# A change to a kernel

A Trainium2 kernel in raw Bass for eight cores. Each change is traced through the code before it is run; then its result is given, and at the end why.

## The inputs

From the reference program:

~~~python
D_MODEL = 1024
BATCH = 8
SEQ = 2048
DEPTH = 1
N_MEM = 256
CONV_DIM = 512
CONV_WIDTH = 31
N_HEADS = 8
N_KV_HEADS = 2
HEAD_DIM = 64
WINDOW = 128
BLOCK = 128
N_MEM_HEADS = 4
MEM_HEAD_DIM = 128
N_BUCKETS = 32
MAX_DISTANCE = 128
N_BRANCHES = 3
D_FF = int(math.ceil(8 * D_MODEL / 3 / 256)) * 256
DEEPNORM_ALPHA = (2 * DEPTH) ** 0.25
DEEPNORM_BETA = (8 * DEPTH) ** -0.25
LN_EPS = 1e-5
NEG_INF = -1e30
ATTN_Q_DIM = N_HEADS * HEAD_DIM
KV_DIM = N_KV_HEADS * HEAD_DIM
MEM_DIM = N_MEM_HEADS * MEM_HEAD_DIM
IN_WIDTHS = (2 * CONV_DIM, ATTN_Q_DIM, KV_DIM, KV_DIM, MEM_DIM, N_BRANCHES * D_MODEL)
IN_DIM = sum(IN_WIDTHS)
kernel_name = "hybrid_conv_window_gqa_memory_encoder"
def setup_inputs(seed: int = 0) -> dict:
    key = jax.random.key(seed)
    ks = jax.random.split(key, 24)
    f32 = jnp.float32
    L = DEPTH
    def nrm(k, shape, scale):
        return jax.random.normal(k, shape, f32) * scale
    beta = DEEPNORM_BETA
    return {
        "x": nrm(ks[0], (BATCH, SEQ, D_MODEL), 1.0),
        "mem": nrm(ks[1], (BATCH, N_MEM, D_MODEL), 1.0),
        "rel_bias": nrm(ks[2], (N_BUCKETS, N_HEADS), 0.5),
        "w_in": nrm(ks[3], (L, D_MODEL, IN_DIM), D_MODEL ** -0.5),
        "b_gate": nrm(ks[4], (L, N_BRANCHES * D_MODEL), 0.1),
        "conv_dw_w": nrm(ks[5], (L, CONV_WIDTH, CONV_DIM), CONV_WIDTH ** -0.5),
        "conv_dw_b": nrm(ks[6], (L, CONV_DIM), 0.02),
        "conv_ln_g": 1.0 + nrm(ks[7], (L, CONV_DIM), 0.02),
        "conv_ln_b": nrm(ks[8], (L, CONV_DIM), 0.02),
        "w_conv_out": nrm(ks[9], (L, CONV_DIM, D_MODEL), beta * CONV_DIM ** -0.5),
        "attn_sink": nrm(ks[10], (L, N_HEADS), 0.5),
        "w_attn_out": nrm(ks[11], (L, ATTN_Q_DIM, D_MODEL), beta * ATTN_Q_DIM ** -0.5),
        "w_mem_kv": nrm(ks[12], (L, D_MODEL, 2 * MEM_DIM), D_MODEL ** -0.5),
        "w_mem_out": nrm(ks[13], (L, MEM_DIM, D_MODEL), beta * MEM_DIM ** -0.5),
        "w_o": nrm(ks[14], (L, D_MODEL, D_MODEL), beta * D_MODEL ** -0.5),
        "ln1_g": 1.0 + nrm(ks[15], (L, D_MODEL), 0.02),
        "ln1_b": nrm(ks[16], (L, D_MODEL), 0.02),
        "w_ffn_in": nrm(ks[17], (L, D_MODEL, 2 * D_FF), D_MODEL ** -0.5),
        "w_ffn_out": nrm(ks[18], (L, D_FF, D_MODEL), beta * D_FF ** -0.5),
        "ln2_g": 1.0 + nrm(ks[19], (L, D_MODEL), 0.02),
        "ln2_b": nrm(ks[20], (L, D_MODEL), 0.02),
    }
~~~

## The kernel

This version passes the check below. Parts that the changes do not touch are left out, as marked.

~~~python
import math
import numpy as np
import concourse.bass as bass
import concourse.mybir as mybir
from concourse.bass_utils import run_bass_kernel_spmd
F32 = mybir.dt.float32
BF16 = mybir.dt.bfloat16
ALU = mybir.AluOpType
AF = mybir.ActivationFunctionType
D = 1024
T = 2048
NMEM = 256
# ... lines 13 to 29 left out
class Eng:
    def __init__(self, nc, eng, name, plan):
        self.nc, self.eng, self.name = nc, eng, name
# ... lines 33 to 39 left out
    def wait(self, deps):
        for tok in _flat(deps):
            if tok[0] == "E":
                _, src, v = tok
# ... lines 44 to 48 left out
                if self.plan is not None:
                    self.eng.wait_ge(src.sem, src.vmap[v])
            else:
# ... lines 52 to 55 left out
                self.eng.wait_ge(sem, val)
                self.seen[k] = val
    def run(self, fn, deps=(), inc=True):
        self.wait(deps)
        ins = fn()
        if inc:
            self.v += 1
            if self.plan is None or self.v in self.plan[self.name]:
                ins.then_inc(self.sem, 1)
                self.real += 1
                self.vmap[self.v] = self.real
            return ("E", self, self.v)
        return None
# ... lines 69 to 85 left out
def _build(plan):
    nc = bass.Bass("TRN2", target_bir_lowering=False)
    def din(name, shape):
        return nc.dram_tensor(name, list(shape), F32, kind="ExternalInput").ap()
    x_d = din("x", [T, D])
# ... lines 91 to 105 left out
    w_out_d = din("w_out", [128, 4, 3, 4, 256])
    w_o_d = din("w_o", [128, 8, D])
    w_f1_d = din("w_f1", [22, 128, 4, 4, 128])
    w_f2_d = din("w_f2", [128, 22, D])
    ln1_d = din("ln1", [2, D])
    ln2_d = din("ln2", [2, D])
    out_d = nc.dram_tensor("out", [T, D], F32, kind="ExternalOutput").ap()
# ... lines 113 to 119 stand in the diff
    dve = Eng(nc, nc.vector, "dve", plan)
    pool = Eng(nc, nc.gpsimd, "pool", plan)
    sp = Eng(nc, nc.sync, "sp", plan)
    engines = [pe, act, dve, pool, sp]
    _slot_n = [0]
    def new_slot(name="s"):
        _slot_n[0] += 1
        return Slot(nc, f"{name}{_slot_n[0]}")
    def dma(e, out, in_, slot, deps=()):
        e.wait(deps)
        e.eng.dma_start(out=out, in_=in_).then_inc(slot.sem, 16)
        slot.count += 16
        return slot.tok()
    ARENA = nc.alloc_sbuf_tensor("arena", [128, int(203.75 * KB) // 2], BF16)
    def V(kb, shape, dt=BF16, p0=0):
        esz = 2 if dt == BF16 else 4
        n = 1
        for s in shape[1:]:
            n *= s
        off = int(round(kb * KB))
        a = ARENA[p0:p0 + shape[0], off // 2: off // 2 + (n * esz) // 2]
        if dt != BF16:
            a = a.bitcast(dt)
        if len(shape) >= 3:
            names = "abcdefg"[:len(shape) - 1]
            pat = "p (" + " ".join(names) + ") -> p " + " ".join(names)
            a = a.rearrange(pat, **{nm: shape[i + 1] for i, nm in enumerate(names[:-1])})
        return a
# ... lines 148 to 156 left out
    stt = nc.alloc_sbuf_tensor("stt", [128, 4, 4], F32)
    mvt = nc.alloc_sbuf_tensor("mvt", [128, 4, 4], F32)
    hsum = nc.alloc_sbuf_tensor("hsum", [128, 2, 16], F32)
# ... lines 160 to 164 left out
    ps = nc.alloc_psum_tensor("ps", [128, 8, 512], F32)
    psb = ps[:].bitcast(BF16)
    class Banks:
# ... lines 168 to 182 left out
        def alloc(self, n=1):
            if self.split:
                return self._take((self.pairs if n == 2 else self.singles).pop(0), n)
            if n == 2 and self.ptr % 2:
                self.ptr = (self.ptr + 1) % 8
            b = self.ptr
            self.ptr = (self.ptr + n) % 8
            return self._take(b, n)
        def release(self, b, tok, n=1):
            for i in range(n):
                self.free[b + i].append(tok)
                self.busy[b + i] = False
            if self.split:
                (self.pairs if n == 2 else self.singles).append(b)
# ... lines 197 to 199 left out
    banks = Banks()
    def bank2(b):
        return ps[:, b:b + 2, :].rearrange("p a b -> p (a b)")
    def mm(out, lhsT, rhs, start, stop, deps=(), inc=False, onto=False):
        return pe.run(lambda: nc.tensor.matmul(out, lhsT, rhs, start=start, stop=stop, skip_group_check=onto), deps, inc)
# ... lines 205 to 209 left out
    UW = T + 48
# ... lines 211 to 248 left out
    def load(out, in_, deps=(), e=None, name="ld"):
        return dma(e or pool, out, in_, new_slot(name), deps)
    t_glu, t_xt = {}, [[None] * 2 for _ in range(4)]
    def load_glu(c, half=None):
# ... lines 253 to 265 left out
    t_identf = pool.run(lambda: nc.gpsimd.affine_select(
        out=ident_f[:], in_=ident_f[:], pattern=[[-1, 128]], compare_op=ALU.not_equal,
        fill=1.0, base=0, channel_multiplier=1), [t_idz])
# ... lines 269 to 310 left out
    def group8(lhs, rhs, k, deps, out=None):
        b, dd = banks.alloc(1)
        for kc in range(8):
# ... lines 314 to 321 left out
        b, tk = group8(lambda kc: wglu[:, c, 1, kc, :], lambda kc: xT[:, k, kc, :], k, [t_glu[c, 1]])
# ... lines 323 to 330 left out
        b, tk = group8(lambda kc: wglu[:, c, 0, kc, :], lambda kc: xT[:, k, kc, :], k, [t_glu[c, 0]])
# ... lines 332 to 340 left out
        b, tk = group8(lambda kc: wq[:, kc, h * 128:(h + 1) * 128], lambda kc: xT[:, k, kc, :], k, [t_wq])
# ... lines 342 to 344 left out
        b, tk = group8(lambda kc: wkv[:, kc, 0:128], lambda kc: xT[:, k, kc, :], k, [t_wkv])
        t_k[k] = evac(kT[:, k * 512:(k + 1) * 512], ps[:, b, :], [tk])
        banks.release(b, t_k[k])
    def p_v(k):
        b, dd = banks.alloc(1)
# ... lines 350 to 357 left out
        b, tk = group8(lambda kc: wqm[:, kc, h * 128:(h + 1) * 128], lambda kc: xT[:, k, kc, :], k, [t_wqm])
# ... lines 359 to 362 left out
    def p_mk(h):
        b, dd = banks.alloc(1)
        for kc in range(8):
# ... lines 366 to 369 left out
    def p_mv(mc):
        b, dd = banks.alloc(1)
        for kc in range(8):
# ... lines 373 to 383 left out
        for _ in range(3):
# ... lines 385 to 390 left out
    def setup_bias():
        b, dd = banks.alloc(1)
# ... lines 393 to 404 left out
    def setup_rev():
        for kb in range(3):
            src = bass.AP(Brev.tensor, Brev[:, 0, kb * 128 + 127:kb * 128 + 128].offset,
# ... lines 408 to 430 left out
    def uq_issue(i):
        k, c = cunits[i]
        r3 = i % 3
        deps = [uq_free[r3], btab["st"], btab["cw"]] + [ud_tok[kk, c] for kk in range(max(k - 1, 0), min(k + 2, 4))]
        for r in range(4):
            lo = 32 + 512 * k - 15 + r
            src = bass.AP(u_d, c * UW + lo, [[4 * UW, 32], [32 * 4 * UW, 4], [1, 540]])
# ... lines 438 to 440 left out
    def conv_steps(k):
        steps = []
        S = {}
        def conv_c(c):
            i = 4 * k + c
            assert len(t_mv) == 2
            b, dd = banks.alloc(1)
            for jg in range(8):
                for j in range(4):
                    tk = mm(ps[32 * j:32 * j + 32, b, :], cw[:, c, j * 8 + jg, :], UQr[i % 3][:, j, 4 * jg:4 * jg + 512],
                            jg == 0, jg == 7, [dd, btab["cw"], uq_tok[i]] if jg == 0 and j == 0 else (),
                            inc=(jg == 7 and j == 3))
# ... lines 453 to 462 left out
        def stats():
            b, dd = banks.alloc(1)
# ... lines 465 to 475 left out
            t1 = dve.run(lambda: nc.vector.tensor_scalar(
                out=mv[:, 0:4], in0=ps[:, b, 0:4], scalar1=1.0 / 512, scalar2=None, op0=ALU.mult), [t_b, cst["sp"]])
            t2 = dve.run(lambda: nc.vector.tensor_scalar(
                out=ex, in0=ps[:, b, 4:8], scalar1=1.0 / 512, scalar2=LN_EPS, op0=ALU.mult, op1=ALU.add), [t_b])
            banks.release(b, t2)
            t3 = dve.run(lambda: nc.vector.tensor_tensor(out=tmp, in0=mv[:, 0:4], in1=mv[:, 0:4], op=ALU.mult), [t1])
            S["v"] = dve.run(lambda: nc.vector.tensor_tensor(out=ex, in0=ex, in1=tmp, op=ALU.subtract), [t2, t3])
        def split():
# ... lines 484 to 487 left out
            for i in range(3):
                o = sp3[:].rearrange("p b (s i) -> p i s b", s=2)[:, i]
                src = v if i == 0 else r
# ... lines 491 to 495 left out
        def tr():
            b, dd = banks.alloc(1)
# ... lines 498 to 503 left out
        def bcast():
            b, dd = banks.alloc(2)
# ... lines 506 to 551 left out
    def w_S(n, kb):
# ... lines 553 to 555 left out
        b, dd = banks.alloc(2)
# ... lines 557 to 566 left out
        def mult():
# ... lines 568 to 571 left out
    def w_V(n):
        res = wst["S", n]
        assert otm_free[n % 2] is not None
        b, dd = banks.alloc(2)
        for g in range(2):
            for h in range(4):
                for i, (kblk, rp, t_b) in enumerate(res):
                    tk = mm(ps[:, b + g, h * 128: h * 128 + 65], PTw[rp][:, g, h * 128:(h + 1) * 128],
                            vaug[:, kblk, g, :], i == 0, i == len(res) - 1,
                            [t_b, dd, t_v[kblk // 4], t_vones] if g + h == 0 else (),
                            inc=(g == 1 and h == 3 and i == len(res) - 1))
# ... lines 583 to 599 left out
    def w_T(n):
        b, dd = banks.alloc(1)
        r = n % 2
        t_o = wst.pop(("V", n))
        of = otm[r].rearrange("p a b c -> p (a b c)")
# ... lines 605 to 609 left out
        src = psb[:, b, 0:512].rearrange("p (a b) -> p a b", a=4)
        t_oT[n] = dve.run(lambda: nc.vector.tensor_copy(qT[:, :, n * 128:(n + 1) * 128], src), [t_tr])
        banks.release(b, t_oT[n])
    def w_steps(n):
        def s0():
            w_S(n, 0)
        def s1():
# ... lines 617 to 631 left out
    def m_S(u):
        tt, h = munits[u]
        r = u % 2
        b, dd = banks.alloc(2)
# ... lines 636 to 641 left out
    def m_V(u):
        tt, h = munits[u]
        r = u % 2
        t_e = mst.pop(("S", u))
        assert om_free[r] is not None
        b, dd = banks.alloc(2)
        for tbl in range(4):
            for mc in range(2):
                tk = mm(ps[:, b + tbl // 2, (tbl % 2) * 256:(tbl % 2) * 256 + 129],
                        PTm[r][:, mc, tbl * 128:(tbl + 1) * 128], vm129[:, mc, h, :], mc == 0, mc == 1,
                        [t_e, dd, t_mv[0], t_mv[1], t_vm1] if (tbl == 0 and mc == 0) else (), inc=(tbl == 3 and mc == 1))
        PTm_free[r] = [tk]
        dn = mdn[:, r, :]
        base = ps[:, b, 0:1].offset
        pstr = ps[:].ap[0][0]
        pst = ps[:, b:b + 2, :].tensor
        den = bass.AP(pst, base + 128, [[pstr, 128], [512, 2], [256, 2]])
        num = bass.AP(pst, base, [[pstr, 128], [512, 2], [256, 2], [1, 128]])
        t_rc = dve.run(lambda: nc.vector.reciprocal(dn[:, 0:4].rearrange("p (a b) -> p a b", a=2), den), [tk])
        rd_b = bass.AP(mdn, dn[:, 0:1].offset, [[mdn[:].ap[0][0], 128], [2, 2], [1, 2], [0, 128]])
        t_o = dve.run(lambda: nc.vector.tensor_tensor(
            out=omtm[r].rearrange("p (a b) c -> p a b c", a=2), in0=num, in1=rd_b, op=ALU.mult), [t_rc, om_free[r]])
        banks.release(b, t_o, 2)
        mst["V", u] = t_o
        om_free[r] = None
    def m_T(u):
        tt, h = munits[u]
        r = u % 2
        t_o = mst.pop(("V", u))
        b, dd = banks.alloc(1)
        for tbl in range(4):
            t_tr = pe.run(lambda: nc.tensor.transpose(
                psb[:, b, tbl * 128:(tbl + 1) * 128], omtm[r][:, tbl, :], ident_bf[:]),
                [t_o, dd, t_ident] if tbl == 0 else (), inc=(tbl == 3))
        om_free[r] = [t_tr]
        t_omT[u] = evac(qmT[:, h, tt * 512:(tt + 1) * 512], psb[:, b, 0:512], [t_tr])
        banks.release(b, t_omT[u])
# ... lines 679 to 686 left out
        return ([(1.0, s)] if u < 16 else []) + ([(1.0, v)] if u else [])
    merged = [V(54, [128, 2, T]), V(116.5, [128, 2, T]), V(124.5, [128, 2, T]), V(132.5, [128, 2, T])]
    wgs = [V(32, [128, 3, 8, 256]), V(175.75, [128, 3, 8, 256])]
    wos = [V(48, [128, 3, 4, 256]), V(187.75, [128, 3, 4, 256])]
    gb = [V(44 + 2 * i, [128, 512], F32) for i in range(2)] + [V(62 + 2 * i, [128, 512], F32) for i in range(3)]
    gb_free = [[] for _ in range(5)]
# ... lines 693 to 700 stand in the diff
        for b in range(3):
            t_wg[dp, b] = load(wgs[r][:, b], w_g_d[:, dp, b], deps)
    def load_wos(dp, deps):
        t_wo_[dp] = load(wos[dp % 2], w_out_d[:, dp], deps)
    def cache_w1(n):
        j0 = w1c["j"]
        w1c["j"] = min(22, j0 + n)
# ... lines 708 to 738 stand in the diff
        bk, tk = group8(lambda kc: wg[:, b, kc, dci * 128:(dci + 1) * 128], lambda kc: xT[:, tt, kc, :], tt, [t_wg[dp, b]])
        r = c_state["i"] % 5
        c_state["i"] += 1
        t = act.run(lambda: nc.scalar.activation(
            gb[r], ps[:, bk, :], AF.Tanh, bias=bgate[:, b * 8 + dc:b * 8 + dc + 1], scale=0.5), [tk, gb_free[r], t_bg])
        banks.release(bk, t)
        c_state[b] = (r, t)
    def c_out(dp, tt, dci, b):
        wo = wos[dp % 2]
        if b == 0:
            src = lambda kc: U0[:, kc, 512 * tt:512 * tt + 512]
            dep = [t_sT[tt, c] for c in range(4)]
        elif b == 1:
            src = lambda kc: qT[:, kc, 512 * tt:512 * tt + 512]
            dep = [t_oT[n] for n in range(4 * tt, 4 * tt + 4)]
        else:
            src = lambda kc: qmT[:, kc, 512 * tt:512 * tt + 512]
            dep = [t_omT[u] for u in range(4 * tt, 4 * tt + 4)]
        bk, dd = banks.alloc(1)
        for kc in range(4):
            tk = mm(ps[:, bk, :], wo[:, b, kc, dci * 128:(dci + 1) * 128], src(kc), kc == 0, kc == 3,
                    [dd, t_wo_[dp], dep] if kc == 0 else (), inc=(kc == 3))
        r, t = c_state[b]
        t_y = dve.run(lambda: nc.vector.scalar_tensor_tensor(
            out=gb[r], in0=gb[r], scalar=1.0, in1=ps[:, bk, :], op0=ALU.add, op1=ALU.mult), [tk, t])
        banks.release(bk, t_y)
        c_state["y", b] = t_y
        c_state["last"] = tk
        if b == 1:
            r0 = c_state[0][0]
            c_state["s"] = pool.run(lambda: nc.gpsimd.tensor_tensor(out=gb[r0], in0=gb[r0], in1=gb[r], op=ALU.add),
                                    [c_state["y", 0], t_y])
            gb_free[r] = [c_state["s"]]
        elif b == 2:
            r0 = c_state[0][0]
            t_mg[dp, tt, dci] = pool.run(lambda: nc.gpsimd.tensor_tensor(
                out=merged[dp][:, dci, tt * 512:(tt + 1) * 512], in0=gb[r0], in1=gb[r], op=ALU.add), [c_state["s"], t_y])
            gb_free[r0] = [t_mg[dp, tt, dci]]
            gb_free[r] = [t_mg[dp, tt, dci]]
    def c_main(dp, tt):
        out = []
        for dci in range(2):
            for b in range(3):
                out.append((1.7, lambda dci=dci, b=b: c_gate(dp, tt, dci, b)))
                out.append((0.85, lambda dci=dci, b=b: c_out(dp, tt, dci, b)))
        return out
    def in_order(order, **queues):
        queues = {k: [it for it in q if it[1] is not None] for k, q in queues.items()}
        at = dict.fromkeys(queues, 0)
        for ch in order:
            queues[ch][at[ch]][1]()
# ... lines 790 to 801 stand in the diff
        return [(1.7, lambda h=h: p_q(k, h)) for h in range(4)]
    def kv_list(k):
        return [(1.7, lambda: p_k(k)), (1.7, lambda: p_v(k))]
    def qm_list(k):
        return [(1.7, lambda h=h: p_qm(k, h)) for h in range(4)]
    def run(fn):
        return (0.0, fn)
    def cat(ls):
        return [x for l in ls for x in l]
    W = [w_steps(n) for n in range(17)]
    M = [m_steps(u) for u in range(17)]
    CV = [conv_steps(k) for k in range(4)]
    straight(g_list(0, [0]))
    setup_bias()
    t_wq = load(wq, w_q_d)
    t_wkv = load(wkv, w_kv_d)
    t_wqm = load(wqm, w_qm_d)
    t_memt = load(memT, memt_d)
    t_wmk = [load(wmk[:, i], w_mkv_d[:, i]) for i in range(2)]
    load_xt(2)
    load_xt(3)
    straight(g_list(0, [1]) + [run(setup_cw)] + g_list(1, [0, 1]) +
# ... lines 824 to 826 left out
    straight(q_list(0) + [run(setup_rev)] + kv_list(0) + q_list(1) + kv_list(1))
    mkv = [(0.9, lambda h=h: p_mk(h)) for h in range(4)] + [(1.7, lambda mc=mc: p_mv(mc)) for mc in range(2)]
    wg_slot = [new_slot("wga") for _ in range(3)]
    wos_slot = new_slot("wosa")
    def wg_drip(b, i):
        def go():
            assert (3, 3) in t_u
            t_wg[0, b] = dma(pool, wgs[0][:, b, 2 * i:2 * i + 2], w_g_d[:, 0, b, 2 * i:2 * i + 2], wg_slot[b], [pe.tok()])
        return (1.0, go, lambda: (3, 3) in t_u)
    def wos_drip(b):
        def go():
            assert (3, 3) in t_q
            t_wo_[0] = dma(pool, wos[0][:, b], w_out_d[:, 0, b], wos_slot, [pe.tok()])
        return (2.0, go, lambda: (3, 3) in t_q)
# ... lines 841 to 847 stand in the diff
             u=[(0.3, lambda u=u: m_T(u)) for u in range(16)], c=cat(CV), g=[wg_drip(b, i) for b in range(3) for i in range(4)],
             o=[wos_drip(b) for b in range(3)], b=[(1.0, load_b)], k=[(1.0, lambda: cache_w1(1))] * 8)
    while due:
        tick()
    banks.merge()
# ... lines 853 to 880 stand in the diff
    e_state = {}
# ... lines 882 to 913 stand in the diff
        return act.run(lambda: nc.scalar.activation(junk, buf, AF.Square, accum_out=st[:, 1:2]), deps)
    def ln_tiny(t_st, k, sum_ap, ei):
        st = stt[:, k % 4, :]
        mv = mvt[:, k % 4, :]
        t1 = dve.run(lambda: nc.vector.tensor_scalar(
            out=mv[:, 0:1], in0=sum_ap, scalar1=1.0 / D, scalar2=None, op0=ALU.mult), [t_st])
        t2 = dve.run(lambda: nc.vector.scalar_tensor_tensor(
            out=mv[:, 1:2], in0=mv[:, 0:1], scalar=mv[:, 0:1], in1=eps_t[:, ei:ei + 1],
            op0=ALU.mult, op1=ALU.subtract), [t1, t_eps])
        return dve.run(lambda: nc.vector.scalar_tensor_tensor(
            out=mv[:, 1:2], in0=st[:, 1:2], scalar=1.0 / D, in1=mv[:, 1:2], op0=ALU.mult, op1=ALU.subtract), [t2])
    def ln_rstd(t3, k, out):
        return pool.run(lambda: nc.gpsimd.tensor_tensor(
            out=out, in0=mvt[:, k % 4, 1:2], in1=eps_t[:, 2:3], op=ALU.pow), [t3, t_eps])
    def ln_center(buf, tab, k, deps):
        return dve.run(lambda: nc.vector.scalar_tensor_tensor(
            out=buf, in0=buf, scalar=mvt[:, k % 4, 0:1], in1=tab, op0=ALU.subtract, op1=ALU.mult), deps)
    def ln_scale(buf, dst, rs, tab, deps):
        return dve.run(lambda: nc.vector.scalar_tensor_tensor(
            out=dst, in0=buf, scalar=rs, in1=tab, op0=ALU.mult, op1=ALU.add), deps)
    def ln_scale_ap(buf, mid, dst, rs, tab, deps):
        t = act.run(lambda: nc.scalar.activation(mid, buf, AF.Identity, scale=rs), deps)
        return pool.run(lambda: nc.gpsimd.tensor_tensor(out=dst, in0=mid, in1=tab, op=ALU.add), [t])
    d_state = {}
    t_x1T = [None] * 16
    def d_mm(tb):
        bO, dO = banks.alloc(2)
        for half in range(2):
            for kc in range(8):
                tk = mm(ps[:, bO + half, :], merged[kc // 2][:, kc % 2, tb * 128:(tb + 1) * 128],
                        w_o_sb[:, kc, half * 512:(half + 1) * 512], kc == 0, kc == 7,
                        [dO, t_wo] + [t_mg[dp, tb // 4, i] for dp in range(4) for i in range(2)]
                        if (half == 0 and kc == 0) else (), inc=(half == 1 and kc == 7))
# ... lines 947 to 972 stand in the diff
        if on_dve:
            t_ln = ln_scale(xb, x1b[r], rs, b1, deps)
        else:
            t_ln = ln_scale_ap(xb, Z[tb % 2], x1b[r], rs, b1, deps)
            z_free[tb % 2] = t_ln
# ... lines 978 to 985 stand in the diff
        bT, dT = banks.alloc(1)
        for kc in range(8):
            t_tr = pe.run(lambda: nc.tensor.transpose(
                psb[:, bT, kc * 128:(kc + 1) * 128], x1b[r][:, kc * 128:(kc + 1) * 128], ident_bf[:]),
                [t_cb, dT] if kc == 0 else (), inc=(kc == 7))
        x1b_free[r] = [t_tr]
        d_state["tr", tb] = (bT, t_tr)
    def d_Tev(tb):
        bT, t_tr = d_state.pop(("tr", tb))
        t_x1T[tb] = act.run(lambda: nc.scalar.copy(
            x1T[:, tb // 8, (tb // 4) % 2, :, (tb % 4) * 128:(tb % 4 + 1) * 128], psb[:, bT, :].rearrange("p (a b) -> p a b", a=8)), [t_tr])
        banks.release(bT, t_x1T[tb])
    s_out = [new_slot("out") for _ in range(3)]
    hb_slot = [new_slot("hb") for _ in range(3)]
    hb_free = [[], [], []]
    hb_tok = {}
    def e_start():
        e_state["dep"] = pe.tok()
# ... lines 1004 to 1123 stand in the diff
            accum_out=hsum[:, 1, tb:tb + 1]), [tk, hb_x[tb]])
        banks.release(bO, t_h, 2)
        t_st2 = ln_stats(xb, [t_h], tb)
        t3 = ln_tiny(t_st2, tb, hsum[:, 1, tb:tb + 1], 0)
        t_rs2 = ln_rstd(t3, tb, rs16[:, 16 + tb:17 + tb])
        t_y = ln_center(xb, ln2t[0], tb, [t3, e_state["ln2"]])
        t_ln = ln_scale(xb, xb, rs16[:, 16 + tb:17 + tb], ln2t[1], [t_rs2, t_y])
        hb_free[r] = [dma(sp, out_d[tb * 128:(tb + 1) * 128, :], xb, s_out[r], [t_ln])]
        load_hb(tb + 3)
    hb_x = {}
    def hb_prep(tb):
        if tb < 16:
            hb_x[tb] = ln_scale_ap(HB[tb % 3], HB[tb % 3], HB[tb % 3], rs16[:, tb:tb + 1], ln1t[:, 1, :], [hb_tok[tb], d_state["rs", tb]])
    chain = {"k": -2}
    def d_chain(last):
        k = chain["k"]
        chain["k"] += 1
        if 0 <= k - 2 < 16:
            d_Tpe(k - 2)
        if k + 2 < 16:
            d_S(k + 2)
# ... lines 1145 to 1182 stand in the diff
                load_hb(tb)
            hb_prep(0)
        for tb in range(8 * P, 8 * P + 8):
            if tb % 8 < 7:
                hb_prep(tb + 1)
            f2_block(tb)
# ... lines 1189 to 1195 stand in the diff
    half, max_exact = 16, 8
    base = np.where(rel > 0, half, 0)
    n = np.abs(rel)
    nf = np.maximum(n, 1).astype(np.float32)
    large = max_exact + (np.log(nf / np.float32(max_exact)) / np.float32(math.log(128 / max_exact))
                         * np.float32(half - max_exact)).astype(np.int32)
    large = np.minimum(large, half - 1)
    return base + np.where(n < max_exact, n, large)
def _consts():
    j = np.arange(512)
    rel = j - 255
    valid = (np.abs(rel) <= 128) & (j < 511)
    bucket = _t5_bucket_np(rel.astype(np.int32))
    onehot = np.zeros((32, 512), np.float32)
    onehot[bucket[valid], j[valid]] = 1.0
    relvalid = valid.astype(np.float32)[None, :]
    return onehot, relvalid
def prepare_inputs(inputs):
    f = lambda a: np.ascontiguousarray(np.asarray(a, dtype=np.float32))
    onehot, relvalid = _consts()
    w_in = np.asarray(inputs["w_in"][0], np.float32)
    w_glu = w_in[:, :1024].reshape(8, 128, 2, 4, 128).transpose(1, 3, 2, 0, 4)
    w_q = w_in[:, 1024:1536].reshape(8, 128, 2, 4, 64).transpose(1, 0, 3, 2, 4).reshape(128, 8, 512)
    w_kv = w_in[:, 1536:1792].reshape(8, 128, 256).transpose(1, 0, 2)
    w_qm = w_in[:, 1792:2304].reshape(8, 128, 512).transpose(1, 0, 2)
    w_g = w_in[:, 2304:].reshape(8, 128, 3, 4, 256).transpose(1, 3, 2, 0, 4)
    outs = np.stack([np.asarray(inputs[k][0], np.float32) for k in ("w_conv_out", "w_attn_out", "w_mem_out")], 0)
    w_out = outs.reshape(3, 4, 128, 4, 256).transpose(2, 3, 0, 1, 4)
# ... lines 1224 to 1230 stand in the diff
    dwp = np.concatenate([dww, np.zeros((1, 512), np.float32)], 0)
    dwsc = dwp.reshape(8, 4, 4, 4, 32).transpose(1, 4, 2, 3, 0).reshape(128, 128)
    cv = np.stack([np.asarray(inputs[k][0], np.float32).reshape(4, 128).T
                   for k in ("conv_dw_b", "conv_ln_g", "conv_ln_b")], 1).reshape(128, 12)
    shared = {
        "rbp": f(inputs["rel_bias"]),
        "sinkp": f(np.asarray(inputs["attn_sink"][0])[None, :]),
        "onehot": onehot, "relvalid": relvalid,
        "bgate": f(np.asarray(inputs["b_gate"][0]).reshape(24, 128).T),
        "dwsc": f(dwsc), "cvec": f(cv),
        "w_glu": f(w_glu), "w_q": f(w_q), "w_kv": f(w_kv), "w_qm": f(w_qm), "w_mkv": f(w_mkv),
        "w_g": f(w_g), "w_out": f(w_out), "w_o": f(w_o), "w_f1": f(w_f1), "w_f2": f(w_f2),
        "ln1": f(np.stack([np.asarray(inputs["ln1_g"][0]), np.asarray(inputs["ln1_b"][0])], 0)),
        "ln2": f(np.stack([np.asarray(inputs["ln2_g"][0]), np.asarray(inputs["ln2_b"][0])], 0)),
    }
    x = np.asarray(inputs["x"], np.float32)
    mem = np.asarray(inputs["mem"], np.float32)
    xt = x.reshape(8, 4, 512, 8, 128).transpose(0, 4, 1, 3, 2)
    memt = mem.reshape(8, NMEM, 8, 128).transpose(0, 3, 2, 1)
    return [dict(shared, x=np.ascontiguousarray(x[b]), xt=f(xt[b]), memt=f(memt[b])) for b in range(8)]
def kernel(**inputs):
    in_maps = prepare_inputs(inputs)
    nc = build_nc()
    res = run_bass_kernel_spmd(nc, in_maps, core_ids=list(range(8)))
    return np.stack([np.asarray(r["out"], np.float32) for r in res.results], 0)
~~~

## The check

Each version is built for the chip and then run in the instruction-level simulator with its race detector on. The run must end, and the outputs must be finite and agree with the reference within bounds. A version can fail by a data race, a semaphore race, a deadlock, NaN or inf, wrong values, a read of memory that it has not written, or a refusal by the build. The simulator fills memory that was never written with NaN and refuses most reads of bytes that still belong to an earlier tile. The race detector takes semaphore waits and drains, with what follows from them, as order. Queue order serves between TensorE's matmuls and transposes, except in the row-tile case below; on another engine it does not order a compute instruction's write after an earlier compute instruction's read, whatever the distance. It also counts as data races, when nothing orders them, two engines on one PSUM bank and 32-partition quadrant, reads included; two matmuls from different row tiles of one tiling mode into one bank and quadrant; and two Pool instructions in which different Q7 cores both read or both write the same 16 partitions, the cores being counted from each operand's start partition. A wait on an engine's compute instruction covers its earlier compute instructions. Most reads of SBUF or PSUM bytes last written under another tensor's name are refused, padding included.

## Change 1, to the kernel above

~~~diff
--- before.py
+++ after.py
@@ -113,7 +113,6 @@
     gexp_d = nc.dram_tensor("gexp_scratch", [8, 512], BF16, kind="Internal")
     u_d = nc.dram_tensor("u_scratch", [128, 4, T + 48], BF16, kind="Internal")
     w1b_d = nc.dram_tensor("w1_bf16_cache", [22, 128, 4, 4, 128], BF16, kind="Internal").ap()
-    w1f_d = nc.dram_tensor("w1_forms", [12, 128, 7, 4, 128], BF16, kind="Internal").ap()
     y_d = nc.dram_tensor("y_scratch", [T, D], F32, kind="Internal").ap()
     pe = Eng(nc, nc.tensor, "pe", plan)
     act = Eng(nc, nc.scalar, "act", plan)
@@ -693,8 +692,7 @@
     t_wg, t_wo_ = {}, {}
     c_state = {"i": 0}
     t_mg = {}
-    NFOLD = 12
-    w1c = {"j": NFOLD}
+    w1c = {"j": 0}
     w1_raw = {}
     def load_wg(dp, deps):
         r = dp % 2
@@ -708,31 +706,11 @@
         t = load(w1b_d[j0:w1c["j"]], w_f1_d[j0:w1c["j"]], [pe.tok()])
         for j in range(j0, w1c["j"]):
             w1_raw[j] = t
-    FG = [V(156.5 + 7 * i, [128, 7, 4, 128]) for i in range(2)]
-    fg_slot = [new_slot("fg") for _ in range(2)]
-    fs_slot = [new_slot("fs") for _ in range(2)]
-    fold_ld, fold_st = {}, {}
     def fold(buf, dep):
         G = buf.rearrange("p s k c -> p s (k c)")
-        def twice(sl):
-            return bass.AP(G.tensor, G[:, sl, 0:1].offset, [[G.ap[0][0], 128], [0, 2], [1, 512]])
-        t1 = dve.run(lambda: nc.vector.tensor_tensor(out=G[:, 4:6, :], in0=G[:, 2:4, :], in1=twice(0), op=ALU.add), [dep])
-        dve.run(lambda: nc.vector.tensor_tensor(out=G[:, 6, :], in0=G[:, 1, :], in1=G[:, 0, :], op=ALU.subtract))
-        return dve.run(lambda: nc.vector.tensor_tensor(out=G[:, 2:4, :], in0=G[:, 2:4, :], in1=twice(1), op=ALU.add), [t1])
-    def fold_load(v):
-        if v < NFOLD:
-            fold_ld[v] = dma(pool, FG[v % 2][:, 0:4], w_f1_d[v], fg_slot[v % 2], [fold_st.get(v - 2), a_done])
-    def fold_sum(v):
-        t = fold(FG[v % 2], fold_ld[v])
-        fold_st[v] = dma(sp, w1f_d[v], FG[v % 2], fs_slot[v % 2], [t])
-    fold_n = {"i": 0}
-    def fold_step():
-        i = fold_n["i"]
-        fold_n["i"] += 1
-        if i % 12 == 5 and i >= 12:
-            fold_load(i // 12 + 1)
-        if i % 12 == 11:
-            fold_sum(i // 12)
+        t1 = dve.run(lambda: nc.vector.tensor_tensor(out=G[:, 4:6, :], in0=G[:, 1:3, :], in1=G[:, 0:2, :], op=ALU.subtract), [dep])
+        t2 = dve.run(lambda: nc.vector.tensor_tensor(out=G[:, 6, :], in0=G[:, 2, :], in1=G[:, 4, :], op=ALU.subtract), [t1])
+        return dve.run(lambda: nc.vector.tensor_tensor(out=G[:, 1, :], in0=G[:, 3, :], in1=G[:, 6, :], op=ALU.subtract), [t2])
     def c_gate(dp, tt, dci, b):
         dc = 2 * dp + dci
         wg = wgs[dp % 2]
@@ -790,12 +768,10 @@
             at[ch] += 1
             tick()
         assert all(at[k] == len(queues[k]) for k in queues)
-    def straight(items, folds=False):
+    def straight(items):
         for _, f in items:
             f()
             tick()
-            if folds:
-                fold_step()
     def g_list(k, cs=range(4)):
         return [it for c in cs for it in ((1.7, lambda c=c: g_gate(k, c)), (1.7, lambda c=c: g_a(k, c)))]
     def q_list(k):
@@ -841,7 +817,7 @@
     def load_b():
         load_wg(1, [[t_sT[3, c] for c in range(4)]])
         load_wos(1, [])
-        cache_w1(2)
+        cache_w1(3)
     mains = (qm_list(0) + qm_list(1) + mkv + q_list(2) + kv_list(2) + g_list(2) + g_list(3) + q_list(3) + kv_list(3) +
              qm_list(2) + qm_list(3) + c_main(0, 0) + c_main(0, 1) + c_main(0, 2) + c_main(0, 3))
     in_order(ORDER, a=mains, w=cat(W), m=cat(M), t=[(0.3, lambda n=n: w_T(n)) for n in range(16)],
@@ -853,28 +829,31 @@
     w_o_sb = V(140.5, [128, 8, D])
     ln1t = V(193.75, [128, 2, D], F32)
     ln2t = [V(0, [128, D], F32), V(12, [128, D], F32)]
-    X1 = [V(68 + 4 * i, [128, D], F32) for i in range(12)]
+    X1 = [V(156.5 + 4 * i, [128, D], F32) for i in range(4)] + [V(68 + 4 * i, [128, D], F32) for i in range(12)]
     HB = [V(o, [128, D], F32) for o in (112, 58, 62)]
     x1T = V(0, [128, 2, 2, 8, 512])
-    SA = V(156.5, [128, 5, 4, 512])
+    SA = V(156.5, [128, 3, 4, 512])
     x1b = [V(62 + 2 * i, [128, D]) for i in range(3)]
     w2 = [V(68 + 2 * j, [128, D]) for j in range(22)]
     actT = [V(116.5 + 2 * j, [128, 1024]) for j in range(20)] + [V(54, [128, 1024]), V(56, [128, 1024])]
-    w1s = [V(32 + 7 * i, [128, 7, 4, 128]) for i in range(3)]
-    TG = [[V(176.5 + 8 * n + 2 * i, [128, 512], F32) for i in range(4)] for n in range(2)]
-    TU = [V(4 + 2 * i, [128, 512], F32) for i in range(3)]
+    w1s = [V(o, [128, 7, 4, 128]) for o in (32, 39, 46, 186.5)]
+    TU = [V(168.5 + 2 * i, [128, 512], F32) for i in range(3)]
+    TG = [V(174.5 + 2 * i, [128, 512], F32) for i in range(6)]
     junk = V(201.75, [128, D])
     a_done = pe.tok()
-    fold_load(0)
+    gb[0] = V(172.5, [128, 512], F32)
+    gb_free[0] = [gb_free[0], a_done]
+    cache_w1(4)
     t_ln1 = load(ln1t, bass.AP(ln1_d.tensor, 0, [[0, 128], [D, 2], [1, D]]), [a_done, t_sT[3, 3]], sp)
     load_wg(2, [pe.tok()])
     load_wos(2, [])
-    fold_load(1)
-    straight(cat([c_main(1, tt) for tt in range(4)]), True)
+    cache_w1(4)
+    straight(cat([c_main(1, tt) for tt in range(4)]))
     load_wg(3, [pe.tok()])
     load_wos(3, [])
     t_wo = load(w_o_sb, w_o_d, [a_done])
-    straight(cat([c_main(2, tt) for tt in range(4)]), True)
+    cache_w1(3)
+    straight(cat([c_main(2, tt) for tt in range(4)]))
     dp2_done = pe.tok()
     w1_tok = {}
     s_w2 = new_slot("w2")
@@ -882,32 +861,34 @@
     a_tok = {}
     w2_tok = {}
     def load_w2(j):
-        w2_tok[j] = load(w2[j], w_f2_d[:, j, :], x1_free[j // 2 + (12 if j < 8 else 0)])
-    w1_free = [[dp2_done], [], []]
-    w1_slot = [new_slot("w1") for _ in range(3)]
+        w2_tok[j] = load(w2[j], w_f2_d[:, j, :], x1_free[4 + j // 2])
+    w1_free = [[dp2_done], [dp2_done, gb_free[0]], [], []]
+    w1_slot = [new_slot("w1") for _ in range(4)]
     def load_w1(u):
         if u < 44:
-            r, v = u % 3, u % 22
-            if v < NFOLD:
-                w1_tok[u] = dma(sp, w1s[r], w1f_d[v], w1_slot[r], [w1_free[r], fold_st[v]])
-            else:
-                w1_tok[u] = dma(sp, w1s[r][:, 0:4], w1b_d[v], w1_slot[r], [w1_free[r], w1_raw[v]])
+            w1_tok[u] = dma(sp, w1s[u % 4][:, 0:4], w1b_d[u % 22], w1_slot[u % 4], [w1_free[u % 4], w1_raw[u % 22]])
     def fold_w1(u):
-        if u < 44 and u % 22 >= NFOLD:
-            w1_tok[u] = fold(w1s[u % 3], w1_tok[u])
-    straight(cat([c_main(3, tt) for tt in range(4)]), True)
+        if u < 44:
+            w1_tok[u] = fold(w1s[u % 4], w1_tok[u])
+    t_x, x1_st, x1_free = {}, {}, {}
+    x_slot = [new_slot("x") for _ in range(16)]
+    st_slot = [new_slot("st") for _ in range(16)]
+    def load_x(tb, deps):
+        t_x[tb] = dma(sp, X1[tb], x_d[tb * 128:(tb + 1) * 128, :], x_slot[tb], deps)
+    load_w1(0)
+    load_w1(1)
+    for tb in range(4):
+        load_x(tb, [dp2_done])
+    straight(cat([c_main(3, tt) for tt in range(2)]))
+    fold_w1(0)
+    straight(c_main(3, 2))
+    fold_w1(1)
+    straight(c_main(3, 3))
     c_done = pe.tok()
     g_done = t_mg[3, 3, 1]
-    w1_free[1] = w1_free[2] = [c_done, g_done]
-    t_x, x1_st, x1_free = {}, {}, {}
-    x_slot = [new_slot("x") for _ in range(12)]
-    st_slot = [new_slot("st") for _ in range(12)]
-    def load_x(tb):
-        t_x[tb] = dma(sp, X1[tb % 12], x_d[tb * 128:(tb + 1) * 128, :], x_slot[tb % 12], x1_free.get(tb - 12, [c_done]))
-    for tb in range(12):
-        load_x(tb)
-        if tb in (7, 9):
-            load_w1((tb - 7) // 2)
+    w1_free[2] = w1_free[3] = [c_done, g_done]
+    for tb in range(4, 16):
+        load_x(tb, [c_done])
     x1b_free = [[g_done], [g_done], [g_done]]
     def ln_stats(buf, deps, k):
         st = stt[:, k % 4, :]
@@ -947,26 +928,26 @@
         d_state["mm", tb] = (bO, tk)
     def d_H(tb):
         bO, tk = d_state.pop(("mm", tb))
-        xb = X1[tb % 12]
+        xb = X1[tb]
         t_h = dve.run(lambda: nc.vector.scalar_tensor_tensor(
             out=xb, in0=xb, scalar=2.0 * ALPHA, in1=bank2(bO), op0=ALU.mult, op1=ALU.add,
             accum_out=hsum[:, 0, tb:tb + 1]), [tk, t_x[tb]])
         banks.release(bO, t_h, 2)
         d_state["h", tb] = t_h
     def d_S(tb):
-        d_state["st", tb] = ln_stats(X1[tb % 12], [d_state.pop(("h", tb)), c_done, d_state.get(("st", tb - 1))], tb)
+        d_state["st", tb] = ln_stats(X1[tb], [d_state.pop(("h", tb)), c_done, d_state.get(("st", tb - 1))], tb)
     def d_tiny(tb):
         d_state["t3", tb] = ln_tiny(d_state["st", tb], tb, hsum[:, 0, tb:tb + 1], 1)
-    Z = [V(184.5 + 4 * i, [128, D], F32) for i in range(2)]
+    Z = [V(176.5 + 4 * i, [128, D], F32) for i in range(2)]
     z_free = [None, None]
     def d_Y(tb):
-        xb = X1[tb % 12]
+        xb = X1[tb]
         d_state["y", tb] = ln_center(xb, ln1t[:, 0, :], tb, [d_state["t3", tb], t_ln1])
-        x1_st[tb] = dma(sp, y_d[tb * 128:(tb + 1) * 128, :], xb, st_slot[tb % 12], [d_state["y", tb]])
+        x1_st[tb] = dma(sp, y_d[tb * 128:(tb + 1) * 128, :], xb, st_slot[tb], [d_state["y", tb]])
     def d_rstd(tb):
         d_state["rs", tb] = ln_rstd(d_state.pop(("t3", tb)), tb, rs16[:, tb:tb + 1])
     def d_C(tb, on_dve):
-        xb = X1[tb % 12]
+        xb = X1[tb]
         r = tb % 3
         deps = [d_state["rs", tb], d_state.pop(("y", tb)), x1b_free[r], z_free[tb % 2]]
         rs, b1 = rs16[:, tb:tb + 1], ln1t[:, 1, :]
@@ -978,8 +959,6 @@
         d_state["cb", tb] = t_ln
         d_state["ln"] = t_ln
         x1_free[tb] = [x1_st[tb], t_ln]
-        if tb + 12 < 16:
-            load_x(tb + 12)
     def d_Tpe(tb):
         r = tb % 3
         t_cb = d_state.pop(("cb", tb))
@@ -1004,120 +983,133 @@
         hb_free[1] = [e_state["dep"]]
     sa_tok = {}
     def e_sums(P, deps):
-        q = x1T[:, P].rearrange("p h k t -> p (h k t)")
-        def quarter(i, n=1):
-            return q[:, 2048 * i:2048 * (i + n)].rearrange("p (a b) -> p a b", a=n)
-        def twice(i):
-            return bass.AP(q.tensor, q[:, 2048 * i:2048 * i + 1].offset, [[q.ap[0][0], 128], [0, 2], [1, 2048]])
-        S = SA.rearrange("p s k t -> p s (k t)")
-        t = [t_x1T[8 * P:8 * P + 8], fold_st[NFOLD - 2], fold_st[NFOLD - 1], deps]
-        sa_tok[P, 4] = dve.run(lambda: nc.vector.tensor_tensor(
-            out=S[:, 4:5, :], in0=quarter(3), in1=quarter(0), op=ALU.subtract), t)
-        sa_tok[P, 2] = dve.run(lambda: nc.vector.tensor_tensor(
-            out=S[:, 2:4, :], in0=quarter(1, 2), in1=twice(0), op=ALU.subtract))
-        sa_tok[P, 0] = dve.run(lambda: nc.vector.tensor_tensor(
-            out=S[:, 0:2, :], in0=quarter(1, 2), in1=twice(3), op=ALU.subtract))
-    tg_free = [[c_done], z_free]
-    tu_free = [[]]
-    late = {"act": [], "pool": []}
-    def run_late(kind, n=1):
-        for _ in range(n):
-            if late[kind]:
-                late[kind].pop(0)()
-    def f1_unit(u):
+        A11, A12 = x1T[:, P, 0, 0:4, :], x1T[:, P, 0, 4:8, :]
+        A21, A22 = x1T[:, P, 1, 0:4, :], x1T[:, P, 1, 4:8, :]
+        def sub(out, a, b, d=(), op=ALU.subtract):
+            f = "p k t -> p (k t)"
+            return dve.run(lambda: nc.vector.tensor_tensor(
+                out=out.rearrange(f), in0=a.rearrange(f), in1=b.rearrange(f), op=op), d)
+        t1 = sub(SA[:, 0], A21, A22, [t_x1T[8 * P:8 * P + 8], deps], ALU.add)
+        t2 = sub(SA[:, 1], SA[:, 0], A11, [t1])
+        t3 = sub(A21, A11, A21)
+        t4 = sub(SA[:, 2], A12, SA[:, 1], [t2])
+        sa_tok[P] = [None, t1, t2, t3, t4]
+    t_free = {}
+    unit = {}
+    silu12 = []
+    def f1_operands(u):
         P, v = u // 22, u % 22
-        i, up = v // 2, v % 2
-        n = (v // 2) % 2
-        load_w1(u + 2)
-        W = w1s[u % 3]
-        A11, A22 = x1T[:, P, 0, 0:4, :], x1T[:, P, 1, 4:8, :]
-        T3, T4, T1 = TU if up else TG[n][0:3]
-        t_free = tu_free[0] if up else tg_free[n]
-        (ba, da), (bb, db), (bc, dc), (bd, dd) = [banks.alloc(1) for _ in range(4)]
-        def prod(b, form, rhs, first, deps):
-            for kc in range(4):
-                tk = mm(ps[:, b, :], W[:, form, kc, :], rhs[:, kc, :], first and kc == 0, kc == 3,
-                        deps if kc == 0 else (), inc=(kc == 3), onto=not first)
-            return tk
-        def grab(dst, b, deps):
-            return act.run(lambda: nc.scalar.copy(dst, ps[:, b, :]), deps)
-        tM3 = prod(ba, 2, A11, True, [da, w1_tok[u], t_x1T[8 * P:8 * P + 8]])
-        t3 = grab(T3, ba, [tM3, t_free, sa_tok[P, 0]])
-        run_late("act")
-        tM4 = prod(bb, 5, A22, True, [db])
-        t4 = grab(T4, bb, [tM4])
-        s = pool.run(lambda: nc.gpsimd.tensor_tensor(out=T3, in0=T3, in1=T4, op=ALU.add), [t3, t4])
-        run_late("act")
-        tM1 = prod(bc, 6, SA[:, 4], True, [dc, sa_tok[P, 4]])
-        t1 = grab(T1, bc, [tM1])
-        s1 = pool.run(lambda: nc.gpsimd.tensor_tensor(out=T1, in0=T3, in1=T1, op=ALU.add), [s, t1])
-        run_late("pool", 2)
-        tM6 = prod(bd, 4, SA[:, 3], True, [dd, sa_tok[P, 2]])
-        tM5 = prod(ba, 1, SA[:, 2], False, [t3])
-        tM2 = prod(bb, 0, SA[:, 1], False, [t4, sa_tok[P, 0]])
-        tM7 = prod(bc, 3, SA[:, 0], False, [t1])
-        w1_free[u % 3] = [tM7]
-        e_state["mm"] = tM7
-        def dsub(dst, b, deps, op):
-            return dve.run(lambda: nc.vector.tensor_tensor(out=dst, in0=dst, in1=ps[:, b, :], op=op), deps)
-        g = dsub(T3, ba, [tM5, s1], ALU.subtract)
-        if not up:
-            N = TG[n][3]
-            sg12 = act.run(lambda: nc.scalar.activation(T4, ps[:, ba, :], AF.Silu), [g])
-            banks.release(ba, sg12)
-            h = dsub(T1, bb, [tM2], ALU.subtract)
-            sg21 = act.run(lambda: nc.scalar.activation(N, ps[:, bb, :], AF.Silu), [h])
-            banks.release(bb, sg21)
-        else:
-            sg12, sg21, sg22, sg11 = e_state["sg"]
-            G3, G4, G1, GN = TG[n]
-            j1, j2 = actT[2 * i], actT[2 * i + 1]
-            a_tok[2 * i + 1, 0] = dve.run(lambda: nc.vector.tensor_tensor(
-                out=j2[:, 0:512], in0=ps[:, ba, :], in1=G4, op=ALU.mult), [sg12, g, e_state["dep"]])
-            banks.release(ba, a_tok[2 * i + 1, 0])
-            h = dsub(T1, bb, [tM2], ALU.subtract)
-            a_tok[2 * i, 1] = dve.run(lambda: nc.vector.tensor_tensor(
-                out=j1[:, 512:1024], in0=ps[:, bb, :], in1=GN, op=ALU.mult), [sg21, h])
-            banks.release(bb, a_tok[2 * i, 1])
-        c22 = dsub(T1, bd, [tM6, h], ALU.add)
-        banks.release(bd, c22)
-        c11 = dsub(T3, bc, [tM7, g], ALU.add)
-        banks.release(bc, c11)
-        if not up:
-            e_state["sg"] = [sg12, sg21, None, None]
-            sg = e_state["sg"]
-            def silu22():
-                sg[2] = act.run(lambda: nc.scalar.activation(T1, T1, AF.Silu), [c22])
-            def silu11():
-                sg[3] = act.run(lambda: nc.scalar.activation(T3, T3, AF.Silu), [c11])
-            late["act"] += [silu22, silu11]
-        else:
-            sg = e_state["sg"]
-            def mul22():
-                a_tok[2 * i + 1, 1] = pool.run(lambda: nc.gpsimd.tensor_tensor(
-                    out=j2[:, 512:1024], in0=T1, in1=G1, op=ALU.mult), [c22, sg[2], e_state["dep"]])
-            def mul11():
-                a_tok[2 * i, 0] = pool.run(lambda: nc.gpsimd.tensor_tensor(
-                    out=j1[:, 0:512], in0=T3, in1=G3, op=ALU.mult), [c11, sg[3]])
-                tg_free[n] = [a_tok[2 * i, 0], a_tok[2 * i, 1]]
-                tu_free[0] = [a_tok[2 * i, 0]]
-            late["pool"] += [mul11, mul22] if v == 21 else [mul22, mul11]
-        fold_w1(u + 2)
+        return (P, v // 2, v % 2, w1s[u % 4], x1T[:, P, 0, 0:4, :], x1T[:, P, 0, 4:8, :],
+                x1T[:, P, 1, 0:4, :], x1T[:, P, 1, 4:8, :])
+    def prod(b, W, form, rhs, first, deps):
+        for kc in range(4):
+            tk = mm(ps[:, b, :], W[:, form, kc, :], rhs[:, kc, :], first and kc == 0, kc == 3,
+                    deps if kc == 0 else (), inc=(kc == 3), onto=not first)
+        return tk
+    def grab(buf, b, deps):
+        return act.run(lambda: nc.scalar.copy(buf, ps[:, b, :]), deps)
+    def plus(buf, b, deps):
+        return dve.run(lambda: nc.vector.tensor_tensor(out=buf, in0=buf, in1=ps[:, b, :], op=ALU.add), deps)
+    def silu(buf, src, deps):
+        return act.run(lambda: nc.scalar.activation(buf, src, AF.Silu), deps)
+    def times(dst, up, gate, deps, eng=None):
+        if eng is None:
+            return pool.run(lambda: nc.gpsimd.tensor_tensor(out=dst, in0=up, in1=gate, op=ALU.mult), deps)
+        return dve.run(lambda: nc.vector.tensor_tensor(out=dst, in0=up, in1=gate, op=ALU.mult), deps)
+    def f1_period(cur, prev, fill=lambda: None):
+        if cur is not None:
+            load_w1(cur + 2)
+            P, i, up, W, A11, A12, A21, A22 = f1_operands(cur)
+            n = i % 2
+            s = unit[cur] = {"T": TU if up else [TG[n], TG[2 + n], TG[4], TG[5]], "f": (3, 3, 3) if up else (n, n, 2)}
+            free = t_free.setdefault(("u",) if up else ("g", n), {})
+            s["x"], dx = banks.alloc(1)
+            t = prod(s["x"], W, 0, A11, True, [dx, w1_tok[cur], t_x1T[8 * P:8 * P + 8]])
+            s["t1"] = grab(s["T"][0], s["x"], [t, free.get("11"), tg0])
+        if prev is not None:
+            q = unit[prev]
+            Pq, iq, upq, Wq, A11q, A12q, S3q, A22q = f1_operands(prev)
+            g = unit[prev - 1] if upq else None
+            j1, j2 = actT[2 * iq], actT[2 * iq + 1]
+            sa = sa_tok[Pq]
+            t = prod(q["x"], Wq, 5, S3q, False, [q["tu"], sa[3]])
+            q["t3"] = grab(q["T"][2], q["x"], [t, c_free[upq]])
+        fill()
+        if cur is not None:
+            y, dy = banks.alloc(1)
+            t = prod(y, W, 3, A12, True, [dy])
+            s["c11"] = plus(s["T"][0], y, [t, s["t1"]])
+            banks.release(y, s["c11"])
+            if up:
+                gg = unit[cur - 1]
+                a_tok[2 * i, 0] = times(actT[2 * i][:, 0:512], s["T"][0], gg["T"][0], [s["c11"], gg["g11"], e_state["dep"]])
+                free["11"] = a_tok[2 * i, 0]
+                t_free["g", n]["11"] = a_tok[2 * i, 0]
+        if silu12:
+            silu12.pop()()
+        if prev is not None:
+            z, dz = banks.alloc(1)
+            t = prod(z, Wq, 4, SA[:, 0], True, [dz, sa[1]])
+            q["c22"] = plus(q["T"][2], z, [t, q["t3"]])
+            fill()
+        if cur is not None:
+            t = prod(s["x"], W, 6, SA[:, 1], False, [s["t1"], sa_tok[P][2]])
+            s["tu"] = grab(s["T"][1], s["x"], [t, free.get("12"), tg0])
+            if not up:
+                s["g11"] = silu(s["T"][0], s["T"][0], [s["c11"]])
+        if prev is not None:
+            t = prod(q["x"], Wq, 1, A22q, False, [q["t3"]])
+            if not upq:
+                q["g22"] = silu(q["T"][2], q["T"][2], [q["c22"]])
+                q["g21"] = silu(q["T"][3], ps[:, q["x"], :], [t, d_free[0]])
+                banks.release(q["x"], q["g21"])
+            else:
+                a_tok[2 * iq, 1] = d_free[0] = times(j1[:, 512:1024], ps[:, q["x"], :], g["T"][3], [t, g["g21"], e_state["dep"]], dve)
+                banks.release(q["x"], d_free[0])
+            fill()
+            t = prod(z, Wq, 2, SA[:, 2], False, [q["c22"], sa[4]])
+            w1_free[prev % 4] = [t]
+            e_state["mm"] = t
+            q["c12"] = plus(q["T"][1], z, [t, q["tu"]])
+            banks.release(z, q["c12"])
+            if not upq:
+                def later12():
+                    q["g12"] = silu(q["T"][1], q["T"][1], [q["c12"]])
+                silu12.append(later12)
+            else:
+                a_tok[2 * iq + 1, 1] = times(j2[:, 512:1024], q["T"][2], g["T"][2], [q["c22"], g["g22"], e_state["dep"]])
+                c_free[0] = c_free[1] = a_tok[2 * iq + 1, 1]
+                a_tok[2 * iq + 1, 0] = times(j2[:, 0:512], q["T"][1], g["T"][1], [q["c12"], g["g12"]])
+                t_free["u",]["12"] = t_free["g", iq % 2]["12"] = a_tok[2 * iq + 1, 0]
+        if cur is not None:
+            fold_w1(cur + 2)
+    c_free = [None, None]
+    d_free = [None]
     def load_hb(tb):
         if tb < 16:
             r = tb % 3
             hb_tok[tb] = dma(sp, HB[r], y_d[tb * 128:(tb + 1) * 128, :], hb_slot[r], [x1_st[tb], hb_free[r]])
-    def f2_block(tb):
+    f2_jobs = {}
+    def f2_mms(tb):
         c0 = (tb % 8) * 128
         hh = (tb % 8) // 4
+        bO, dO = banks.alloc(2)
+        if tb % 8:
+            order = [(half, j) for half in range(2) for j in range(22)]
+        else:
+            order = [(half, j) for js in (range(20), range(20, 22)) for half in range(2) for j in js]
+        def job(half, j):
+            return mm(ps[:, bO + half, :], actT[j][:, c0:c0 + 128], w2[j][:, half * 512:(half + 1) * 512], j == 0, j == 21,
+                      [dO if j == 0 else None, w2_tok[j], a_tok[j, hh]], inc=((half, j) == (1, 21)))
+        return bO, [lambda half=half, j=j: job(half, j) for half, j in order]
+    def f2_mm(tb):
+        bO, jobs = f2_jobs.pop(tb, None) or f2_mms(tb)
+        for f in jobs:
+            tk = f()
+        return bO, tk
+    def f2_block(tb):
         r = tb % 3
-        bO, dO = banks.alloc(2)
-        for half in range(2):
-            for j in range(22):
-                tk = mm(ps[:, bO + half, :], actT[j][:, c0:c0 + 128],
-                        w2[j][:, half * 512:(half + 1) * 512], j == 0, j == 21,
-                        [dO if j == 0 else None, w2_tok[j], a_tok[j, hh]] if half == 0 else (),
-                        inc=(half == 1 and j == 21))
+        bO, tk = f2_mm(tb)
         xb = HB[r]
         t_h = dve.run(lambda: nc.vector.scalar_tensor_tensor(
             out=xb, in0=xb, scalar=ALPHA, in1=bank2(bO), op0=ALU.mult, op1=ALU.add,
@@ -1145,38 +1137,43 @@
         if 0 <= k - 2 < 16:
             d_Tev(k - 2)
         if 0 <= k < 16:
-            d_C(k, last or k % 3 == 2)
+            d_C(k, last)
         if 0 <= k + 1 < 16:
+            d_tiny(k + 1)
             d_Y(k + 1)
             d_rstd(k + 1)
-        if k + 2 < 16:
-            d_tiny(k + 2)
     for tb in range(16):
         d_mm(tb)
         if tb == 15:
             e_start()
-            e_sums(0, [c_done])
+            e_sums(0, [c_done] + [x1_free[i] for i in range(4)])
         d_H(tb)
         if tb >= 1 and tb != 8:
             d_chain(False)
-    w2_order = list(range(8, 22)) + list(range(8))
+    tg0 = [z_free, c_done, g_done, [x1_free[tb] for tb in range(4)]]
+    w2_order = list(range(22))
     for u in range(22):
-        f1_unit(u)
-        if u % 3 != 2 and chain["k"] < 18:
+        f1_period(u, u - 1 if u else None)
+        if u % 2 and chain["k"] < 18:
             d_chain(True)
-        if u >= 8:
+        if u >= 11:
             for _ in range(2):
                 if w2_order:
                     load_w2(w2_order.pop(0))
+    def f1_drain(u, tb):
+        f2_jobs[tb] = f2_mms(tb)
+        def fill():
+            for _ in range(5):
+                f2_jobs[tb][1].pop(0)()
+        f1_period(None, u, fill)
+    f1_drain(21, 0)
     assert chain["k"] == 18 and not w2_order
     f1_done = [e_state["mm"]]
     for i in range(2):
         e_state["ln2"] = load(ln2t[i], bass.AP(ln2_d.tensor, D * i, [[0, 128], [1, D]]), f1_done, sp)
-    hb_free[0] = [x1_free[11]]
+    hb_free[0] = [x1_free[15]]
     hb_free[2] = x1b_free
     for P in range(2):
-        run_late("act", 2)
-        run_late("pool", 2)
         if P == 0:
             e_sums(1, [e_state["mm"]])
             for tb in range(3):
@@ -1189,7 +1186,8 @@
         if P == 0:
             hb_prep(8)
             for u in range(22, 44):
-                f1_unit(u)
+                f1_period(u, u - 1 if u > 22 else None)
+            f1_drain(43, 8)
     sp.wait([s.tok() for s in s_out])
     return nc, {e.name: set(e.needed) for e in engines}
 def _t5_bucket_np(rel):
@@ -1224,7 +1222,7 @@
     w_mkv = np.asarray(inputs["w_mem_kv"][0], np.float32).reshape(8, 128, 2, 512).transpose(1, 2, 0, 3)
     w_o = np.asarray(inputs["w_o"][0], np.float32).reshape(8, 128, 1024).transpose(1, 0, 2)
     w1 = np.asarray(inputs["w_ffn_in"][0], np.float32).reshape(2, 4, 128, 2, 11, 2, 128)
-    w_f1 = np.stack([w1[0, :, :, :, :, 0], w1[1, :, :, :, :, 1], w1[0, :, :, :, :, 1], w1[1, :, :, :, :, 0]], 0)
+    w_f1 = np.stack([w1[0, :, :, :, :, 0], w1[0, :, :, :, :, 1], w1[1, :, :, :, :, 1], w1[1, :, :, :, :, 0]], 0)
     w_f1 = w_f1.transpose(4, 3, 2, 0, 1, 5).reshape(22, 128, 4, 4, 128)
     w_f2 = np.asarray(inputs["w_ffn_out"][0], np.float32).reshape(22, 128, 1024).transpose(1, 0, 2)
     dww = np.asarray(inputs["conv_dw_w"][0], np.float32)
~~~

### Trace

1. The diff in order.
   - The `w1f_d` DRAM tensor goes.
   - `w1c` starts at 0. `FG`, `fold_load`, `fold_sum` and `fold_step` go, and `fold` gets new forms.
   - `straight` loses `folds`, and `load_b` caches 3 blocks.
   - `X1` becomes 16 buffers. `SA` has 3 slots, `w1s` has 4, and `TU`, `TG` and `gb[0]` move.
   - The `cache_w1` calls are spread over the phases. `load_w1` and `fold_w1` cover all units, and four x blocks load early.
   - `d_*` index `X1[tb]`, and `Z` moves to 176.5.
   - `e_sums` is rewritten, with `A21` updated in place.
   - `f1_unit` becomes the two-unit pipeline `f1_period`. `f2_mms` is split into jobs, and `f1_drain` interleaves them.
   - The `d_chain` order and the `w2_order` order change. The host-side stack order of `w_f1` changes.

2. Algebra of the forms. The slots are 0=B11, 1=B12, 2=B22, 3=B21. `fold` gives slot4=B12-B11 and slot5=B22-B12, slot6=B22-slot4, slot1=B21-slot6. `e_sums` gives SA0=A21+A22, SA1=SA0-A11, SA2=A12-SA1, and A21 becomes A11-A21.
   - Bank x takes A11·B11, copied to T0. It then adds slot6·SA1, copied to T1 (call it U2). It then adds slot5·(A11-A21), copied to T2 (U3). It then adds slot1·A22, giving C21.
   - Bank y gives A12·B21, so T0 = C11. Bank z gives slot4·SA0, so T2 = C22. Adding slot2·SA2 gives T1 = U2+P5+P3 = C12.
   - These are the Winograd identities. The destinations match: C11 to `actT[2i]` low, C21 to its high half, C12 and C22 to `actT[2i+1]`.

3. Order inside `fold` and `e_sums`. Could `t3` overwrite A21 while `t1` still reads it? `t2` waits on `t1`, and `t3` follows that wait in the DVE queue. In `fold`, slot 1 is written after the wait on `t2`, which itself waited on `t1`, the reader of slot 1. Both close.

4. Weight cache count: 8 single calls, 3, 4, 4, 3 make 22. Every `w1_raw[v]` exists before `load_w1(0)`.

5. Arena overlaps, in KiB.
   - `w1s` occupies 32–39, 39–46, 46–53, 186.5–193.5; `ln1t` starts at 193.75. `SA` is 156.5–168.5, `TU` 168.5–174.5, `TG` 174.5–186.5, `Z` 176.5–184.5.
   - Slot 0 lies in `wgs[0]` and waits `dp2_done`. Slot 1 also covers the old `gb[0]` at 44–46 and waits `gb_free[0]`, a later Pool token. Slots 2 and 3 wait `[c_done, g_done]`, covering `gb[1]`, `wos[0]`, `wgs[1]`, `wos[1]`.
   - `gb[0]` at 172.5 waits `a_done`. The earlier owners are in unprinted lines, but the PE instructions before `a_done` waited on all of `t_sT`, `t_oT` and `t_omT`, so the branch work had finished.
   - `X1[0..3]` ends at 172.5 and does not meet `gb[0]`.

6. Is the scratch of F1 free at first use? `tg0` holds `z_free`, `c_done`, `g_done` and `x1_free[0..3]`. The first `grab` on ACT waits on it, and later ACT writes to `TG[4]`, `TG[5]`, `TU[2]` follow it. `z_free` is final, since the remaining `d_chain(True)` calls take the DVE path. `SA` waits `x1_free[0..3]`, which exist when tb is 15 because `d_C` has reached 10.

7. Reuse of the weight slots. Period `cur` loads unit cur+2 into the slot of cur-2, whose `w1_free` was set in period cur-1. Unit 4 in period 2 uses unit 0, finished in period 1. Unit 25 in period 23 uses unit 21, finished in `f1_drain(21, 0)`. All precede the load.

8. Reuse of T buffers. T0 of a gate waits `t_free["g", n]["11"]`, within a pass the Pool product two pairs back. T1 waits `"12"`, set one period after the up unit and read at least one period later. T2 waits `c_free`. `TG[5]` waits `d_free[0]`, a DVE product that itself waited `g21`. `silu12` is pushed at the end of period u+1 and popped in the middle of u+2, before the product that needs `g12`. The drain pops it for unit 20 too.

9. PSUM. Each accumulation onto x waits on the preceding ACT copy: `s["t1"]`, `q["tu"]`, `q["t3"]`. Bank z waits `q["c22"]`. `start` is set only on the first product of each bank, so later products add. The Trainium skill's PSUM page says a matmul without `first_mm` adds where the bit is set, and ACT or DVE reads do not alter bits. Three banks are taken per period and x lives under six allocations, so the ring of eight does not return to it. At the drain x, y and z occupy three, the pair at most three with padding, and the new z the next, all distinct.

10. `d_chain`. Could `Square` of tb+4 overwrite `stt` before `ln_tiny(tb)` read it? ACT scaled block tb after waiting `rs(tb)`, which waited `t3(tb)`. S(15) at k=13 follows C(11), still on ACT. `mvt` follows the same chain through `t_st`. Calls: 14 in the loop give k up to 11, then u=1,3,5,7,9,11 bring k to 18, as asserted.

11. `w2` and F2. Loads run at u=11..21, two each, 22 in all. `w2[j]` at 68+2j lies in `X1[4 + j//2]`, and its token is waited. HB[0] at 112 is `X1[15]`, waited through `x1_free[15]`. The drain issues 15 jobs, (0,0) to (0,14), whose `a_tok` exist. The rest ends in (1,21), which carries the increment. Is `actT` overwritten in pass 1 while F2 of pass 0 reads it? The products wait on pass 1 matmuls directly or through DVE, and the tensor-engine page states that matmuls complete in program order.

12. Deadlock: each dependency names a token already emitted, and queues issue in emission order, so no cycle forms. SA for P=1 waits `e_state["mm"]`, the last product of unit 21. `ln2t` over `x1T` part 0 waits the same.

13. Precision: three chained bf16 roundings in forms and sums add error against the old variant. The bound is not printed, so this remains a modest risk. New slots add about eight semaphores net; the total cannot be formed.

14. No fault has been found. The riskiest access is the in-place write of A21 and the moved scratch over `X1`, `Z` and `gb[0]`; `[t1]` before `t3` and `tg0` close these. A pass is expected, with accuracy the leftover doubt.

Verdict before the run: it passes the check (chance of passing: 82 in 100).

### Result

The version passed the check. It also gave the right result on a Trainium2 chip.

## Why change 1 passed

A near version failed with a data race:

~~~text
RaceCondition: Single-core race (core 0)
WRITE(arena) without proper synchronization with prior op READ(arena) that updates dq_st97 to 16, but this WRITE only waited on dq_st97 >= 0. The prior op is SDMA packets on HWDGE queue of SP (qSPDynamicHW) engines 0,1,2,3,4,5,6,7,8,9,10,11,12,13,14,15 (#107 on engine 0).
Prior Instruction I-5844 :  SP DMACopy out=[dt.float32@y_scratch_set:[[1024, 128], [1, 1024]]] in=[dt.float32@arena_set+40064:[[52160, 128], [1, 1024]]] queue=qSPDynamicHW mode=Copy oob_is_err=True cce_op=AluOpType.bypass single_packet=False ant_dge_precooked=True  update:S[dq_st97]+=16
[cut]
~~~

From that version to this one:

~~~diff
--- before.py
+++ after.py
@@ -1147,9 +1147,9 @@
         if tb == 15:
             e_start()
-            e_sums(0, [c_done])
+            e_sums(0, [c_done] + [x1_free[i] for i in range(4)])
         d_H(tb)
         if tb >= 1 and tb != 8:
             d_chain(False)
-    tg0 = [z_free, c_done, g_done]
+    tg0 = [z_free, c_done, g_done, [x1_free[tb] for tb in range(4)]]
     w2_order = list(range(22))
     for u in range(22):
~~~

It holds because each byte of `X1` waits for the block's store before it is reused. `X1[0..3]` now lies at 156.5–172.5 KiB, under `SA` (156.5–168.5) and the first two `TU` buffers (168.5–172.5). `d_Y` sends `xb` to `y_d` by an SP DMA, and `d_C` records `x1_free[tb] = [x1_st[tb], t_ln]`. The call `e_sums(0, [c_done] + [x1_free[i] for i in range(4)])` makes the first write of `SA` wait for those stores, and `tg0` does the same for the scratch.

The near version lacked both terms. Its message names the read `arena_set+40064`: 40064 × 4 = 160256 bytes = 156.5 KiB, which is `X1[0]`, stored to `y_scratch`. The printed part of the message names no writer. It is likely `t1` of `e_sums`, whose `SA[:, 0]` covers exactly those 4 KiB. `t_x1T` and `c_done` order the transposes and matmuls before it, but not the DMA's read, hence "only waited on dq_st97 >= 0".

The rule comes from the message and the code: a compute overwrite must be ordered after the reading DMA's completion, here by a wait on that DMA's own semaphore. The Trainium skill's DMA page agrees that a DMA is finished only at its full increment. Restoring only one of the two terms was not run.

The trace in hindsight. The forecast was right. Step 6 decided it: "`SA` waits `x1_free[0..3]`, which exist when tb is 15". Thirteen chain calls precede that point, so `d_C` has run for blocks 0 to 10 and all four entries are set. The step did not say that these entries carry the store token `x1_st`, the part whose absence failed the near version. Other counts hold: 8 + 3 + 4 + 4 + 3 = 22 weight blocks, 15 drain jobs, and a net of eight semaphores. Step 9 undercounts: after u=1, 3, 5, 7, 9 and 11 `d_chain` takes one more bank in `d_Tpe`, so x lives under seven allocations there, not six; the ring of eight still does not return to it, and the conclusion stands. Step 5 rested on left-out lines for the earlier owners. The pass settles the accuracy doubt of step 13 and the semaphore total; the chip run gave the right result as well.

To carry over. When buffers are moved so that new scratch overlays blocks still being stored by DMA, check that the first writer of each overlaid block is ordered after that store too (here by a wait on the store's own semaphore), not only after the compute that used the block.
